# A change to a kernel

A Trainium2 kernel in Tile. Each change is traced through the code before it is run; then its result is given, and at the end why.

## The reference

~~~python
import math
import jax, jax.numpy as jnp
from jax import lax
import numpy as np
D_MODEL = 1024
BATCH = 1
SEQ = 512
DEPTH = 1
DEC_BATCH = 1
DEC_SEQ = 1024
PAST_LEN = 128
MIX_WIDTH = D_MODEL
HEAD_DIM = 64
N_HEADS = 8
N_KV = 2
GROUP = N_HEADS // N_KV
ATTN_WIDTH = N_HEADS * HEAD_DIM
CONV_CH = MIX_WIDTH - ATTN_WIDTH
CONV_K = 31
WINDOW = 128
BLOCK = 128
N_BUCKETS = 32
MAX_DISTANCE = 128
D_FF = 2816
FFN_CONV_K = 3
PROJ_WIDTH = ATTN_WIDTH + 2 * N_KV * HEAD_DIM + 2 * CONV_CH
EPS = 1e-6
NEG = -1e30
kernel_name = "hybrid_bidir_window_gqa_conformer_convffn"
def _rmsnorm(x, g):
    x32 = x.astype(jnp.float32)
    y = x32 * lax.rsqrt(jnp.mean(x32 * x32, axis=-1, keepdims=True) + EPS)
    return (y * g.astype(jnp.float32)).astype(x.dtype)
def _layernorm(x, g, b):
    x32 = x.astype(jnp.float32)
    mu = jnp.mean(x32, axis=-1, keepdims=True)
    xc = x32 - mu
    y = xc * lax.rsqrt(jnp.mean(xc * xc, axis=-1, keepdims=True) + EPS)
    return (y * g.astype(jnp.float32) + b.astype(jnp.float32)).astype(x.dtype)
def _dwconv(x, w, b):
    k = w.shape[0]
    pad = (k - 1) // 2
    y = lax.conv_general_dilated(
        x, w[:, None, :].astype(x.dtype), window_strides=(1,), padding=[(pad, pad)],
        dimension_numbers=("NWC", "WIO", "NWC"), feature_group_count=x.shape[-1])
    return y + b.astype(x.dtype)
def _t5_buckets(rel):
    nb = N_BUCKETS // 2
    ret = (rel > 0).astype(jnp.int32) * nb
    n = jnp.abs(rel)
    max_exact = nb // 2
    nf = jnp.maximum(n, 1).astype(jnp.float32)
    large = max_exact + (jnp.log(nf / max_exact) / math.log(MAX_DISTANCE / max_exact)
                         * (nb - max_exact)).astype(jnp.int32)
    large = jnp.minimum(large, nb - 1)
    return ret + jnp.where(n < max_exact, n, large)
def _band_bias(rel_bias):
    qi = jnp.arange(BLOCK, dtype=jnp.int32)[:, None]
    kj = jnp.arange(3 * BLOCK, dtype=jnp.int32)[None, :] - BLOCK
    rel = kj - qi
    vals = rel_bias.astype(jnp.float32)[_t5_buckets(rel)]
    vals = jnp.transpose(vals, (2, 0, 1)).reshape(N_KV, GROUP, BLOCK, 3 * BLOCK)
    band = jnp.abs(rel) <= WINDOW
    return vals, band
def _band_blocks(t, nb):
    b = t.shape[0]
    tp = jnp.pad(t, ((0, 0), (BLOCK, BLOCK), (0, 0), (0, 0))).reshape(b, nb + 2, BLOCK, N_KV, HEAD_DIM)
    return jnp.concatenate([tp[:, :-2], tp[:, 1:-1], tp[:, 2:]], axis=2)
def _window_attn(q, k, v, bias, band, sink):
    b, s, _ = q.shape
    nb = s // BLOCK
    qb = q.reshape(b, nb, BLOCK, N_KV, GROUP, HEAD_DIM)
    kb = _band_blocks(k.reshape(b, s, N_KV, HEAD_DIM), nb)
    vb = _band_blocks(v.reshape(b, s, N_KV, HEAD_DIM), nb)
    kpos = jnp.arange(nb)[:, None] * BLOCK + jnp.arange(3 * BLOCK)[None, :] - BLOCK
    kvalid = (kpos >= 0) & (kpos < s)
    mask = band[None] & kvalid[:, None, :]
    sc = jnp.einsum("bnqhgd,bnkhd->bnhgqk", qb, kb,
                    preferred_element_type=jnp.float32) * (HEAD_DIM ** -0.5)
    sc = sc + bias[None, None]
    sc = jnp.where(mask[None, :, None, None], sc, NEG)
    sk = sink.astype(jnp.float32).reshape(N_KV, GROUP, 1, 1)
    m = jnp.maximum(jnp.max(sc, axis=-1, keepdims=True), sk)
    p = jnp.exp(sc - m)
    denom = jnp.sum(p, axis=-1, keepdims=True) + jnp.exp(sk - m)
    p = (p / denom).astype(v.dtype)
    o = jnp.einsum("bnhgqk,bnkhd->bnqhgd", p, vb)
    return o.reshape(b, s, ATTN_WIDTH)
def _trunk(x, bias, band, norm_attn_g, w_in, attn_sink, conv_dw_w, conv_dw_b, conv_ln_g,
           conv_ln_b, w_out, norm_ffn_g, w_up, ffn_dw_w, ffn_dw_b, w_down, norm_final_g):
    kv_w = N_KV * HEAD_DIM
    for l in range(DEPTH):
        h = _rmsnorm(x, norm_attn_g[l])
        z = h @ w_in[l]
        q = z[..., :ATTN_WIDTH]
        k = z[..., ATTN_WIDTH:ATTN_WIDTH + kv_w]
        v = z[..., ATTN_WIDTH + kv_w:ATTN_WIDTH + 2 * kv_w]
        c0 = ATTN_WIDTH + 2 * kv_w
        ca = z[..., c0:c0 + CONV_CH]
        cb = z[..., c0 + CONV_CH:]
        a_out = _window_attn(q, k, v, bias, band, attn_sink[l])
        c = ca * jax.nn.sigmoid(cb)
        c = _dwconv(c, conv_dw_w[l], conv_dw_b[l])
        c = jax.nn.silu(_layernorm(c, conv_ln_g[l], conv_ln_b[l]))
        x = x + jnp.concatenate([a_out, c], axis=-1) @ w_out[l]
        h = _rmsnorm(x, norm_ffn_g[l])
        u = _dwconv(h @ w_up[l], ffn_dw_w[l], ffn_dw_b[l])
        x = x + (jax.nn.silu(u[..., :D_FF]) * u[..., D_FF:]) @ w_down[l]
    return _rmsnorm(x, norm_final_g)
def setup_inputs(seed: int = 0) -> dict:
    key = jax.random.key(seed)
    ks = jax.random.split(key, 20)
    f32 = jnp.float32
    nrm = lambda k, shape, scale: jax.random.normal(k, shape, f32) * scale
    return {
        "x_prompt": nrm(ks[0], (BATCH, SEQ, D_MODEL), 1.0),
        "x_sample": nrm(ks[1], (DEC_BATCH, DEC_SEQ, D_MODEL), 1.0),
        "rel_bias": nrm(ks[2], (N_BUCKETS, N_HEADS), 0.5),
        "norm_attn_g": 1.0 + nrm(ks[3], (DEPTH, D_MODEL), 0.02),
        "w_in": nrm(ks[4], (DEPTH, D_MODEL, PROJ_WIDTH), D_MODEL ** -0.5),
        "attn_sink": nrm(ks[5], (DEPTH, N_HEADS), 0.5),
        "conv_dw_w": nrm(ks[6], (DEPTH, CONV_K, CONV_CH), CONV_K ** -0.5),
        "conv_dw_b": nrm(ks[7], (DEPTH, CONV_CH), 0.02),
        "conv_ln_g": 1.0 + nrm(ks[8], (DEPTH, CONV_CH), 0.02),
        "conv_ln_b": nrm(ks[9], (DEPTH, CONV_CH), 0.02),
        "w_out": nrm(ks[10], (DEPTH, MIX_WIDTH, D_MODEL), MIX_WIDTH ** -0.5),
        "norm_ffn_g": 1.0 + nrm(ks[11], (DEPTH, D_MODEL), 0.02),
        "w_up": nrm(ks[12], (DEPTH, D_MODEL, 2 * D_FF), D_MODEL ** -0.5),
        "ffn_dw_w": nrm(ks[13], (DEPTH, FFN_CONV_K, 2 * D_FF), FFN_CONV_K ** -0.5),
        "ffn_dw_b": nrm(ks[14], (DEPTH, 2 * D_FF), 0.02),
        "w_down": nrm(ks[15], (DEPTH, D_FF, D_MODEL), D_FF ** -0.5),
        "norm_final_g": 1.0 + nrm(ks[16], (D_MODEL,), 0.02),
    }
def reference(x_prompt, x_sample, rel_bias, norm_attn_g, w_in, attn_sink, conv_dw_w, conv_dw_b,
              conv_ln_g, conv_ln_b, w_out, norm_ffn_g, w_up, ffn_dw_w, ffn_dw_b, w_down,
              norm_final_g):
    bias, band = _band_bias(rel_bias)
    y_prompt = _trunk(x_prompt, bias, band, norm_attn_g, w_in, attn_sink, conv_dw_w, conv_dw_b,
                      conv_ln_g, conv_ln_b, w_out, norm_ffn_g, w_up, ffn_dw_w, ffn_dw_b, w_down,
                      norm_final_g)
    y_sample = _trunk(x_sample, bias, band, norm_attn_g, w_in, attn_sink, conv_dw_w, conv_dw_b,
                      conv_ln_g, conv_ln_b, w_out, norm_ffn_g, w_up, ffn_dw_w, ffn_dw_b, w_down,
                      norm_final_g)
    return (y_prompt, y_sample)
_drawn_inputs = setup_inputs
def setup_inputs(seed=0):
    import zlib
    import numpy as np
    out = dict(_drawn_inputs(seed))
    spreads = {}
    factors = {'norm_attn_g': 5.847,
     'attn_sink': 8.0,
     'conv_dw_b': 13.579,
     'conv_ln_g': 20.672,
     'conv_ln_b': 20.55,
     'norm_ffn_g': 10.892,
     'ffn_dw_b': 11.234,
     'norm_final_g': 23.557}
    for name, (base, spread) in spreads.items():
        noise = np.random.default_rng([zlib.crc32(name.encode()), seed]).standard_normal(out[name].shape)
        drawn = base * np.exp(spread * noise) if base else spread * noise
        out[name] = __import__('jax').numpy.asarray(drawn.astype(out[name].dtype))
    for name, factor in factors.items():
        out[name] = (out[name] * factor).astype(out[name].dtype)
    return out
~~~

## The kernel

This version passes the check below. Parts that the changes do not touch are left out, as marked.

~~~python
from collections import deque
from contextlib import ExitStack
import concourse.bass as bass
import concourse.tile as tile
from concourse import mybir
from concourse._compat import with_exitstack
from concourse.masks import make_identity
F32 = mybir.dt.float32
F32R = mybir.dt.float32r
BF16 = mybir.dt.bfloat16
AF = mybir.ActivationFunctionType
ALU = mybir.AluOpType
P = 128
D = 1024
KC = D // P
NT = 512
HD = 64
NH = 8
NKV = 2
GRP = NH // NKV
ATT = NH * HD
CCH = 512
CK = 31
PAD = CK // 2
FF = 2816
NJ = FF // P
EPS = 1e-6
NEG = -1e30
QSCALE = HD ** -0.5
COL_K = ATT
COL_V = ATT + NKV * HD
# ... lines 32 to 39 stand in the diff
        for kind, (count, size) in classes.items():
            for i in range(count):
                self.free.append((f"{kind}{i}", size))
    def tile(self, shape, dt=F32, nbytes=4):
        need = nbytes
        for s in shape:
            need *= s
        fits = [s for s in self.free if s[1] >= need]
        if not fits:
            raise RuntimeError(f"no slot for {need} bytes")
        least = min(s[1] for s in fits)
        slot = next(s for s in fits if s[1] == least)
        self.free.remove(slot)
        self.n += 1
        return Held(self, slot, self.pool.tile([P] + list(shape), dt, tag=slot[0], name=f"{slot[0]}_{self.n}", bufs=1))
class Held:
    def __init__(self, slots, slot, t):
        self.slots, self.slot, self.t = slots, slot, t
    def __getitem__(self, i):
        return self.t[i]
    def __del__(self):
        self.slots.free.append(self.slot)
@with_exitstack
def tile_hybrid_encoder(ctx: ExitStack, tc: tile.TileContext, xs, rel_bias, norm_attn_g, w_in,
                        attn_sink, conv_dw_w, conv_dw_b, conv_ln_g, conv_ln_b, w_out, norm_ffn_g,
                        w_up, ffn_dw_w, ffn_dw_b, w_down, norm_final_g, onehot, outs):
    nc = tc.nc
    cst = ctx.enter_context(tc.tile_pool(name="cst", bufs=1))
    big = ctx.enter_context(tc.tile_pool(name="big", bufs=1))
# ... lines 69 to 75 stand in the diff
        return sb.tile(shape, dt)
    def sm(n):
        return sb.tile([n])
    def bank(pool=None):
        if pool is None:
            alone[0] += 1
            pool = (pa, pb, pa)[alone[0] % 3]
        return pool.tile([NT])
    GR = [dict(g=0, nN=1, nb=4, x=xs[0], o=outs[0], T=512), dict(g=1, nN=2, nb=8, x=xs[1], o=outs[1], T=1024)]
    ident = cst.tile([P, P], F32, name="ident")
    nhalf = cst.tile([P, 1], F32, name="nhalf")
# ... lines 87 to 89 left out
    def rstd_of(ss, n, out):
        nc.gpsimd.tensor_scalar(out, ss, 1.0 / n, EPS, op0=ALU.mult, op1=ALU.add)
        nc.gpsimd.tensor_tensor(out, out, nhalf[:], op=ALU.pow)
    def load_x(G, tt):
        x = sb.tile([D])
        nc.sync.dma_start(x[:], G["x"][tt * P:(tt + 1) * P, :])
        return x
    def chunk_raw(src, col):
        raw = sb.tile([KC, P])
        nc.sync.dma_start(raw[:], src[:, col:col + P].rearrange("(k p) c -> p k c", p=P))
        return raw
    def split(raw):
        shape = list(raw.t.shape[1:])
        hi, lo = sb.tile(shape, F32R), sb.tile(shape, F32R)
        nc.scalar.copy(hi[:], raw[:])
        nc.gpsimd.tensor_tensor(lo[:], raw[:], hi[:].bitcast(F32), op=ALU.subtract)
        return hi, lo
# ... lines 107 to 109 left out
    nconv = len(order)
# ... lines 111 to 115 left out
    raws, ws = {}, {}
    def want_raw(i):
        if i < nch and i not in raws and i not in ws:
            raws[i] = chunk_raw(w_in[0], order[i][2])
    def want_w(i):
        if i < nch and i not in ws:
            want_raw(i)
            ws[i] = split(raws.pop(i))
    xq = {0: [load_x(GR[0], tt) for tt in range(4)]}
    want_raw(0)
    make_identity(nc, ident)
    def rows_T(parts, out):
        r = sb.tile([P])
        n = 0
        for src, k in parts:
            nc.scalar.dma_start(r[n:n + k, :], src)
            n += k
        pt = bank()
        nc.tensor.transpose(pt[:, :n], r[:n, :], ident[:n, :n])
        nc.vector.tensor_copy(out, pt[:, :n])
# ... lines 136 to 139 left out
    gA, gF, cvb = vecs[:, 0:8], vecs[:, 8:16], vecs[:, 16:20]
    lng, lnb, fb = vecs[:, 20:24], vecs[:, 24:28], vecs[:, 28:72]
    def norm_in_place(x, k):
        ss, rs = sm(1), sm(1)
        junk = sb.tile([D], BF16, 2)
        if k % 2 == 0:
            nc.scalar.activation(junk[:], x[:], AF.Square, accum_out=ss[:])
        else:
            nc.vector.tensor_tensor_reduce(out=junk[:], in0=x[:], in1=x[:], scale=1.0, scalar=0.0,
                                           op0=ALU.mult, op1=ALU.add, accum_out=ss[:])
        rstd_of(ss[:], D, rs[:])
        nc.vector.tensor_scalar_mul(x[:], x[:], rs[:])
    def transposed(xn, g):
        h = []
        for kc in range(KC):
            pt = bank()
            for i in range(4):
                nc.tensor.transpose(pt[:, i * P:(i + 1) * P], xn[i][:, kc * P:(kc + 1) * P], ident[:])
            hi, lo = sb.tile([NT], F32R), sb.tile([NT], F32R)
            nc.scalar.activation(hi[:], pt[:], AF.Identity, scale=g[:, kc:kc + 1])
            nc.vector.scalar_tensor_tensor(lo[:], pt[:], g[:, kc:kc + 1], hi[:].bitcast(F32),
# ... lines 161 to 184 stand in the diff
            hi, lo = h[kc]
            nc.tensor.matmul(out, whi[:, kc, :], hi[:], start=(kc == 0), stop=False)
            nc.tensor.matmul(out, whi[:, kc, :], lo[:], start=False, stop=False)
            nc.tensor.matmul(out, wlo[:, kc, :], hi[:], start=False, stop=(kc == KC - 1))
# ... lines 189 to 194 stand in the diff
    pending, later, done = deque(), deque(), set()
    def conv_items(g, c, cp):
# ... lines 197 to 203 stand in the diff
            t = off[k]
# ... lines 205 to 215 stand in the diff
        yield cost
        k = 0
        for t in range(1, CK - noff):
            nc.vector.scalar_tensor_tensor(acc, cp[:, t:t + T], w(t), acc, op0=ALU.mult, op1=ALU.add)
            if t % 2 == 1 and k < noff:
                offload(k)
                k += 1
            yield cost
# ... lines 224 to 234 stand in the diff
            try:
                budget -= next(queue[0][1])
            except StopIteration:
                done.add(queue.popleft()[0])
    tanh_t, cpads, kt, vt = {}, {}, {}, {}
    def evac(kind, c, nt, src):
        g, n = (0, 0) if nt == 0 else (1, nt - 1)
        T = GR[g]["T"]
        cols = slice(n * NT, (n + 1) * NT)
        if kind == "cb":
            t = sb.tile([NT])
            nc.scalar.activation(t[:], src, AF.Tanh, scale=0.5)
            tanh_t[nt, c] = t
        elif kind == "ca":
            if n == 0:
                cp = sb.tile([T + 2 * PAD])
                nc.gpsimd.memset(cp[:, 0:PAD], 0.0)
                nc.gpsimd.memset(cp[:, PAD + T:2 * PAD + T], 0.0)
                cpads[g, c] = cp
            cp = cpads[g, c]
            nc.vector.scalar_tensor_tensor(cp[:, PAD + n * NT:PAD + (n + 1) * NT], tanh_t.pop((nt, c))[:], 1.0, src,
                                           op0=ALU.add, op1=ALU.mult)
        elif kind == "q":
            hi, lo = sb.tile([NT], F32R), sb.tile([NT], F32R)
            nc.scalar.activation(hi[:], src, AF.Identity, scale=QSCALE)
            nc.vector.scalar_tensor_tensor(lo[:], src, QSCALE, hi[:].bitcast(F32),
                                           op0=ALU.mult, op1=ALU.subtract)
            for e in range(2):
                for L, s in ((0, hi), (1, lo)):
                    nc.sync.dma_start(
                        qsd[nt][:, L * HD:(L + 1) * HD, 2 * c + e, :].rearrange("b p t -> p b t"),
                        s[e * HD:(e + 1) * HD, :].bitcast(F32).rearrange("p (b t) -> p b t", t=P))
        elif kind == "k":
            hi, lo = sb.tile([NT], F32R), sb.tile([NT], F32R)
            nc.scalar.copy(hi[:], src)
            nc.vector.tensor_tensor(lo[:], src, hi[:].bitcast(F32), op=ALU.subtract)
            for kv in range(NKV):
                if g == 0:
                    kt[0, kv] = [sb.tile([T], F32R) for _ in range(2)]
                for L, s in ((0, hi), (1, lo)):
                    src_k = s[kv * HD:(kv + 1) * HD, :].bitcast(F32)
                    if g == 0:
                        for half in range(2):
                            nc.sync.dma_start(kt[0, kv][L][half * HD:(half + 1) * HD, :].bitcast(F32), src_k)
                    else:
                        nc.sync.dma_start(ksd[:, kv, L, cols], src_k)
        else:
            vs = sb.tile([NT])
            nc.scalar.copy(vs[:], src)
            pt = bank(None if g == 0 else pb)
            for i in range(4):
                nc.tensor.transpose(pt[:, i * P:(i + 1) * P], vs[:, i * P:(i + 1) * P], ident[:])
            vh, vl = sb.tile([NT], F32R), sb.tile([NT], F32R)
            nc.scalar.copy(vh[:], pt[:])
            nc.vector.tensor_tensor(vl[:], pt[:], vh[:].bitcast(F32), op=ALU.subtract)
            if g == 0:
                vt[0] = (vh, vl)
            else:
                for L, v in ((0, vh), (1, vl)):
                    nc.sync.dma_start(vsd[:, n, L, :], v[:].bitcast(F32))
    h1 = {}
    def make_h1(nt):
# ... lines 297 to 303 stand in the diff
        proj(pp[:], ws[i], h1[nt])
        evac(kind, c, nt, pp[:])
        if kind == "ca" and nt != 1:
            g = 0 if nt == 0 else 1
            (pending, later)[g].append(((g, c), conv_items(g, c, cpads.pop((g, c)))))
        pump(budget)
    want_raw(1)
    make_h1(0)
    want_w(0)
    xq[1] = [load_x(GR[1], i) for i in range(4)]
    want_raw(2)
    want_w(1)
# ... lines 316 to 326 left out
    sinkb = cst.tile([P, NH], F32, name="sinkb")
    nc.scalar.dma_start(sinkb[:], attn_sink[0].partition_broadcast(P))
    nsink = cst.tile([P, NH], F32, name="nsink")
    nc.vector.tensor_scalar_mul(nsink[:], sinkb[:], -1.0)
    step(0, 0, 0.0)
    make_h1(1)
    step(1, 0, 0.0)
    want_w(2)
    xq[2] = [load_x(GR[1], 4 + i) for i in range(4)]
    step(2, 0, 4.5)
    step(0, 1, 4.5)
    make_h1(2)
    step(1, 1, 4.5)
    want_raw(3)
    step(0, 2, 4.5)
    ws.pop(0)
    want_w(3)
    step(1, 2, 4.5)
    ws.pop(1)
    step(2, 1, 4.5)
    step(2, 2, 4.5)
    ws.pop(2)
    def bias_to_dram():
        oh = sb.tile([NT])
        nc.scalar.dma_start(oh[:33, :], onehot)
        rb = cst.tile([33, NH], F32, name="rb")
        nc.scalar.dma_start(rb[:32, :], rel_bias)
        nc.vector.memset(rb[32:33, :], NEG)
        pbk = bank()
        nc.tensor.matmul(pbk[:NH, :], rb[:33, :], oh[:33, :], start=True, stop=True)
        bv = sb.tile([NT])
        nc.vector.tensor_copy(bv[:NH, :], pbk[:NH, :])
        bvd = dr.tile([NH, NT], F32, name="bvd")
        nc.scalar.dma_start(bvd[:], bv[:NH, :])
        d = dr.tile([P, NH, NT], F32, name="bbd")
# ... lines 362 to 364 left out
    for i in range(3, nconv):
        want_raw(i + 1)
        for nt in range(3):
            step(i, nt, 4.6)
            if nt == 0:
                want_w(i + 1)
        ws.pop(i)
    for i in range(nconv, nconv + 6):
        want_raw(i + 1)
        step(i, 0, 4.5)
        want_w(i + 1)
        ws.pop(i)
    h1.pop(0)
    bias = []
    b0 = bbd[:]
    def load_bias():
        for h in range(NH):
            bt = sb.tile([3 * P])
            nc.scalar.dma_start(bt[:], bass.AP(b0.tensor, b0.offset + h * NT + P - 1, [[NH * NT - 1, P], [1, 3 * P]]))
            bias.append(bt)
    load_bias()
# ... lines 386 to 397 stand in the diff
    def scores(u):
# ... lines 399 to 410 stand in the diff
        for j in range(GRP):
# ... lines 412 to 418 stand in the diff
                out=p[:, :nk], in0=sc[:, :nk], in1=bias[h][:, off:off + nk], scale=1.0,
                scalar=-3.0e38, op0=ALU.add, op1=ALU.max, accum_out=mx[:, j:j + 1])
            pr.append(p)
        nc.vector.scalar_tensor_tensor(negm[:], mx[:], -1.0, nsink[:, hs], op0=ALU.mult, op1=ALU.min)
        nc.vector.tensor_tensor(es[:], sinkb[:, hs], negm[:], op=ALU.add)
        for j in range(GRP):
            nc.scalar.activation(pr[j][:, :nk], pr[j][:, :nk], AF.Exp, bias=negm[:, j:j + 1],
                                 accum_out=den[:, j:j + 1])
        nc.scalar.activation(es[:], es[:], AF.Exp)
        nc.vector.tensor_tensor(den[:], den[:], es[:], op=ALU.add)
        nc.vector.reciprocal(den[:], den[:])
# ... lines 430 to 445 stand in the diff
        for n, k in enumerate(kts):
            pt = bank(pa)
            for j in range(GRP):
                nc.tensor.transpose(pt[:, j * P:(j + 1) * P], pr[j][:, n * P:(n + 1) * P], ident[:])
            hi, lo = sb.tile([NT], F32R), sb.tile([NT], F32R)
            nc.scalar.copy(hi[:], pt[:])
            nc.vector.tensor_tensor(lo[:], pt[:], hi[:].bitcast(F32), op=ALU.subtract)
            if n == 0:
                po = bank(pa)
            cs = slice((k % 4) * P, (k % 4 + 1) * P)
            vh, vl = (v[:, cs] for v in vt[nt0 + k // 4])
            last = n == len(kts) - 1
            nc.tensor.matmul(po[:], vh, hi[:], start=(n == 0), stop=False)
            nc.tensor.matmul(po[:], vl, hi[:], start=False, stop=False)
# ... lines 460 to 471 stand in the diff
        for c in range(4):
            nc.tensor.transpose(pt[:, c * P:(c + 1) * P], cv[:, c, :], ident[:])
        st, mv, rs = sm(6), sm(2), sm(1)
        nc.vector.bn_stats(st[:], pt[:])
        nc.vector.bn_aggr(mv[:], st[:])
        rstd_of(mv[:, 1:2], 1.0, rs[:])
        xh = sb.tile([CCH])
        nc.vector.tensor_scalar(xh[:], pt[:], mv[:, 0:1], rs[:], op0=ALU.subtract, op1=ALU.mult)
        p2 = bank(pb)
        for c in range(4):
            nc.tensor.transpose(p2[:, c * P:(c + 1) * P], xh[:, c * P:(c + 1) * P], ident[:])
        y, t = sb.tile([4, P]), sb.tile([4, P])
        for c in range(4):
            nc.scalar.activation(y[:, c, :], p2[:, c * P:(c + 1) * P], AF.Identity,
# ... lines 486 to 508 stand in the diff
                x1[i] = x
            else:
                nc.sync.dma_start(x1d[b], x[:])
            ss = sm(1)
# ... lines 513 to 530 stand in the diff
            for L in range(2):
                for half in range(2):
                    nc.sync.dma_start(kt[1, kv][L][half * HD:(half + 1) * HD, :].bitcast(F32), ksd[:, kv, L, :])
        for n in range(2):
            vt[1 + n] = (sb.tile([NT], F32R), sb.tile([NT], F32R))
# ... lines 536 to 576 stand in the diff
        if k not in x1:
            x1[k] = sb.tile([D])
            nc.sync.dma_start(x1[k][:], x1d[k - 4])
    def make_h2(g, n, keep):
        ts = []
        for i in range(n * 4, n * 4 + 4):
            k = i if g == 0 else 4 + i
            a = sb.tile([D])
            if keep:
                load_x1(k)
                src = x1[k]
            else:
                src = a
# ... lines 590 to 596 stand in the diff
        if k < len(seq):
            upr[k, half] = chunk_raw(w_up[0], half * FF + seq[k][1] * P)
    def want_up(k, half):
        if k < len(seq):
            upw[k, half] = split(upr.pop((k, half)))
    def want_dn_raw(k):
        j = seq[k][1]
        dnr[k] = []
        for n in range(2):
            raw = sb.tile([NT])
            nc.sync.dma_start(raw[:], w_down[0, j * P:(j + 1) * P, n * NT:(n + 1) * NT])
            dnr[k].append(raw)
    def split_dn(k):
        return [split(r) for r in dnr.pop(k)]
    def up_half(k, half):
        G, j = seq[k]
        g, nN = G["g"], G["nN"]
        w = upw.pop((k, half))
        pu = []
        for n in range(nN):
            pu.append(bank(pa))
            proj(pu[n][:], w, h2[g, n])
        f = half * NJ + j
        w = lambda t: fw[:, t * 44 + f:t * 44 + f + 1]
        us = []
        def tap(u, c0, c1, src, t):
            nc.vector.scalar_tensor_tensor(u[:, c0:c1], src, w(t), u[:, c0:c1], op0=ALU.mult, op1=ALU.add)
        for n in range(nN):
            u = sb.tile([NT])
            nc.scalar.activation(u[:], pu[n][:], AF.Identity, scale=w(1), bias=fb[:, f:f + 1])
            tap(u, 1, NT, pu[n][:, 0:NT - 1], 0)
            if n > 0:
                tap(u, 0, 1, pu[n - 1][:, NT - 1:NT], 0)
            tap(u, 0, NT - 1, pu[n][:, 1:NT], 2)
            if n < nN - 1:
                tap(u, NT - 1, NT, pu[n + 1][:, 0:1], 2)
            us.append(u)
        return us
    def gate(ug, uv):
        gs = []
        for a, b in zip(ug, uv):
            t = sb.tile([NT])
            nc.scalar.activation(t[:], a[:], AF.Tanh, scale=0.5)
            nc.vector.scalar_tensor_tensor(t[:], t[:], 1.0, a[:], op0=ALU.add, op1=ALU.mult)
            nc.vector.tensor_tensor(t[:], t[:], b[:], op=ALU.mult)
            hi, lo = sb.tile([NT], F32R), sb.tile([NT], F32R)
            nc.scalar.copy(hi[:], t[:])
            nc.gpsimd.tensor_tensor(lo[:], t[:], hi[:].bitcast(F32), op=ALU.subtract)
            gs.append((hi, lo))
        return gs
    def down(G, parts, fin):
        base = 4 * G["g"]
        for tt in range(G["nb"]):
            acc = x1[base + tt]
            c = slice((tt % 4) * P, (tt % 4 + 1) * P)
            for n in range(2):
                pd = down_bank()
                s = slice(n * NT, (n + 1) * NT)
                for x, (gs, wd) in enumerate(parts):
                    hi, lo = gs[tt // 4]
                    wh, wl = wd[n]
                    nc.tensor.matmul(pd[:], hi[:, c], wh[:], start=(x == 0), stop=False)
                    nc.tensor.matmul(pd[:], hi[:, c], wl[:], start=False, stop=False)
                    nc.tensor.matmul(pd[:], lo[:, c], wh[:], start=False, stop=(x == len(parts) - 1))
                nc.vector.tensor_tensor(acc[:, s], pd[:], acc[:, s], op=ALU.add)
            if fin is not None:
                ss, rs = sm(1), sm(1)
                o = sb.tile([D])
                nc.scalar.activation(o[:], acc[:], AF.Square, accum_out=ss[:])
                rstd_of(ss[:], D, rs[:])
                nc.vector.scalar_tensor_tensor(o[:], acc[:], rs[:], fin[:], op0=ALU.mult, op1=ALU.mult)
                nc.sync.dma_start(G["o"][tt * P:(tt + 1) * P, :], o[:])
                x1.pop(base + tt)
    pe_, turn = [], [0]
    def down_bank():
# ... lines 672 to 693 stand in the diff
            h2.pop((G["g"], n))
        fin = sb.tile([D])
        nc.scalar.dma_start(fin[:], norm_final_g.partition_broadcast(P))
        parts = [(x, split_dn(kk)) for x, kk in prev]
        prev.clear()
        down(G, parts, fin)
    for half in range(2):
        want_up_raw(0, half)
    for half in range(2):
# ... lines 703 to 745 stand in the diff
        load_x1(k)
    for k in range(NJ, 2 * NJ):
        ffn_step(k)
    ffn_end(GR[1])
_NAMES = ["x_prompt", "x_sample", "rel_bias", "norm_attn_g", "w_in", "attn_sink", "conv_dw_w",
          "conv_dw_b", "conv_ln_g", "conv_ln_b", "w_out", "norm_ffn_g", "w_up", "ffn_dw_w",
          "ffn_dw_b", "w_down", "norm_final_g"]
def _window_onehot(np):
    oh = np.zeros((33, 512), np.float32)
    edges = (8, 12, 16, 23, 32, 46, 64, 91)
    for i in range(511):
# ... lines 757 to 784 left out
~~~

## The check

Each version is built for the chip and then run in the instruction-level simulator with its race detector on. The run must end, and the outputs must be finite and agree with the reference within bounds. A version can fail by a data race, a semaphore race, a deadlock, NaN or inf, wrong values, a read of memory that it has not written, or a refusal by the build. The simulator fills memory that was never written with NaN and refuses most reads of bytes that still belong to an earlier tile. Tile gives a tile its slot at its first write; tiles of one tag take their slots in the order in which the code first writes them, while other ready work may be reordered; a deadlock over slots is found when the kernel is built. The race detector takes semaphore waits and drains, with what follows from them, as order. Queue order serves between TensorE's matmuls and transposes, except in the row-tile case below; on another engine it does not order a compute instruction's write after an earlier compute instruction's read, whatever the distance. It also counts as data races, when nothing orders them, two engines on one PSUM bank and 32-partition quadrant, reads included; two matmuls from different row tiles of one tiling mode into one bank and quadrant; and two Pool instructions in which different Q7 cores both read or both write the same 16 partitions, the cores being counted from each operand's start partition. A wait on an engine's compute instruction covers its earlier compute instructions. Most reads of SBUF or PSUM bytes last written under another tensor's name are refused, padding included.

## Change 1, to the kernel above

~~~diff
--- before.py
+++ after.py
@@ -32,8 +32,13 @@
 COL_CA = ATT + 2 * NKV * HD
 COL_CB = COL_CA + CCH
 NOFF = (0, 8)
-UN = [0, 0, 1, 1, 1, 0, 1, 1, 1, 0, 1, 1]
-PF = 6.0
+UN = [1, 1, 1, 1, 2, 2]
+PB = 3.0
+PC = 8.0
+PF = 3.5
+U0 = 3
+WOJ = 6
+KEEP = set(range(12))
 class Slots:
     def __init__(self, pool, classes):
         self.pool, self.free, self.n = pool, [], 0
@@ -69,7 +74,7 @@
     dr = ctx.enter_context(tc.tile_pool(name="dr", bufs=1, space=bass.MemoryType.DRAM))
     ps = ctx.enter_context(tc.tile_pool(name="ps", bufs=1, space=bass.MemoryType.PSUM))
     psc_pool = tc.alloc_tile_pool(name="psc", bufs=1, space=bass.MemoryType.PSUM)
-    sb = Slots(big, dict(q=(31, 4096), c=(4, 4224), h=(29, 2048), d=(2, 2176), s=(32, 64)))
+    sb = Slots(big, dict(q=(15, 4096), c=(4, 4224), h=(61, 2048), d=(2, 2176), s=(32, 64)))
     pa, pb = Slots(ps, dict(a=(4, 2048))), Slots(ps, dict(b=(2, 2048)))
     alone = [0]
     def t4(shape, dt=F32):
@@ -161,24 +166,6 @@
                                            op0=ALU.mult, op1=ALU.subtract)
             h.append((hi, lo))
         return h
-    class Pair:
-        def __init__(self, t, n):
-            self.t, self.n = t, n
-        def __getitem__(self, i):
-            return self.t[:, self.n, :]
-    def transposed4(xn, g):
-        h = []
-        for kc in range(KC):
-            pt = bank()
-            for i in range(4):
-                nc.tensor.transpose(pt[:, i * P:(i + 1) * P], xn[i][:, kc * P:(kc + 1) * P], ident[:])
-            hl = sb.tile([2, NT], F32R)
-            hi, lo = Pair(hl, 0), Pair(hl, 1)
-            nc.scalar.activation(hi[:], pt[:], AF.Identity, scale=g[:, kc:kc + 1])
-            nc.vector.scalar_tensor_tensor(lo[:], pt[:], g[:, kc:kc + 1], hi[:].bitcast(F32),
-                                           op0=ALU.mult, op1=ALU.subtract)
-            h.append((hi, lo))
-        return h
     def proj(out, w, h):
         whi, wlo = w
         for kc in range(KC):
@@ -189,6 +176,7 @@
     qsd = [dr.tile([4, P, NH, P], F32, name=f"qsd{i}") for i in range(3)]
     vsd = dr.tile([P, 2, 2, NT], F32, name="vsd")
     ksd = dr.tile([HD, NKV, 2, 1024], F32, name="ksd")
+    catd = dr.tile([8, P, 2, 4 * P], F32, name="catd")
     cvd = [dr.tile([P, 4, G["T"]], F32, name=f"cvd{G['g']}") for G in GR]
     x1d = dr.tile([8, P, D], F32, name="x1d")
     rs2 = cst.tile([P, 12], F32, name="rs2")
@@ -197,7 +185,7 @@
         T = GR[g]["T"]
         w = lambda t: cvw[:, t * 4 + c:t * 4 + c + 1]
         cost = 0.13 + T / 960.0
-        pacc = sb.tile([T])
+        pacc = [sb.tile([NT]) for _ in range(T // NT)]
         noff = NOFF[g]
         off = list(range(CK - noff, CK))
         def offload(k):
@@ -205,11 +193,11 @@
             for n in range(T // NT):
                 a, e = n * NT, (n + 1) * NT
                 if k == 0:
-                    nc.scalar.activation(pacc[:, a:e], cp[:, t + a:t + e], AF.Identity, scale=w(t))
+                    nc.scalar.activation(pacc[n][:], cp[:, t + a:t + e], AF.Identity, scale=w(t))
                 else:
                     pr = sb.tile([NT])
                     nc.scalar.activation(pr[:], cp[:, t + a:t + e], AF.Identity, scale=w(t))
-                    nc.gpsimd.tensor_tensor(pacc[:, a:e], pacc[:, a:e], pr[:], op=ALU.add)
+                    nc.gpsimd.tensor_tensor(pacc[n][:], pacc[n][:], pr[:], op=ALU.add)
         hold = psc_pool.tile([P, 2 * NT], F32, tag="c", name=f"cv_{g}_{c}", bufs=1)
         acc = hold[:, :T]
         nc.vector.tensor_scalar(acc, cp[:, 0:T], w(0), cvb[:, c:c + 1], op0=ALU.mult, op1=ALU.add)
@@ -224,11 +212,13 @@
         while k < noff:
             offload(k)
             k += 1
-        if noff:
-            nc.vector.tensor_tensor(pacc[:], acc, pacc[:], op=ALU.add)
-        else:
-            nc.scalar.copy(pacc[:], acc)
-        nc.sync.dma_start(cvd[g][:, c, :], pacc[:])
+        for n, p in enumerate(pacc):
+            cols = slice(n * NT, (n + 1) * NT)
+            if noff:
+                nc.vector.tensor_tensor(p[:], acc[:, cols], p[:], op=ALU.add)
+            else:
+                nc.scalar.copy(p[:], acc[:, cols])
+            nc.sync.dma_start(cvd[g][:, c, cols], p[:])
         yield cost
     def pump(budget, queue=pending):
         while queue and budget > 0:
@@ -297,7 +287,7 @@
         xt = xq.pop(nt)
         for k, x in enumerate(xt):
             norm_in_place(x, k)
-        h1[nt] = (transposed if nt == 0 else transposed4)(xt, gA)
+        h1[nt] = transposed(xt, gA)
     def step(i, nt, budget):
         kind, c, col = order[i]
         pp = bank(None if i < nconv + 6 else pb)
@@ -386,12 +376,13 @@
     blocks = [(G, b) for G in GR for b in range(G["nb"])]
     NB = len(blocks)
     qt, cats, units = {}, {}, {}
-    def load_q(i):
-        if i < NB and i not in qt:
-            q = sb.tile([NH, P], F32R)
+    def load_q(u):
+        if u < 2 * NB and u not in qt:
+            q = sb.tile([GRP, P], F32R)
+            i, kv = divmod(u, 2)
             nt, b = divmod(i, 4)
-            nc.sync.dma_start(q[:].bitcast(F32), qsd[nt][b])
-            qt[i] = q
+            nc.sync.dma_start(q[:].bitcast(F32), qsd[nt][b, :, kv * GRP:(kv + 1) * GRP, :])
+            qt[u] = q
     def window(i):
         G, b = blocks[i]
         return [k for k in (b - 1, b, b + 1) if 0 <= k < G["nb"]]
@@ -399,12 +390,13 @@
         if u >= 2 * NB:
             return
         i, kv = divmod(u, 2)
-        load_q(i)
+        load_q(u)
+        load_q(u + 1)
         G, b = blocks[i]
         kts = window(i)
         k0, nk = kts[0] * P, len(kts) * P
         off = (kts[0] - b + 1) * P
-        q = qt[i]
+        q = qt.pop(u)
         mx, negm, den, es = sm(GRP), sm(GRP), sm(GRP), sm(GRP)
         hs = slice(kv * GRP, (kv + 1) * GRP)
         pr = []
@@ -412,7 +404,7 @@
             h = kv * GRP + j
             sc = bank(pa)
             for L in range(2):
-                nc.tensor.matmul(sc[:, :nk], q[:, h, :], kt[G["g"], kv][L][:, k0:k0 + nk],
+                nc.tensor.matmul(sc[:, :nk], q[:, j, :], kt[G["g"], kv][L][:, k0:k0 + nk],
                                  start=(L == 0), stop=(L == 1))
             p = sb.tile([3 * P])
             nc.vector.tensor_tensor_reduce(
@@ -430,16 +422,15 @@
         for j in range(GRP):
             nc.scalar.activation(pr[j][:, :nk], pr[j][:, :nk], AF.Identity, scale=den[:, j:j + 1])
         units[u] = pr
-        if kv == 1:
-            qt[i] = None
-    def cat_of(i):
-        if i not in cats:
-            cats[i] = (sb.tile([KC, P], F32R), sb.tile([KC, P], F32R))
-        return cats[i]
+    def cat_of(i, part):
+        if (i, part) not in cats:
+            cats[i, part] = (sb.tile([4, P], F32R), sb.tile([4, P], F32R))
+        return cats[i, part]
     def values(u):
         i, kv = divmod(u, 2)
+        G, b = blocks[i]
         kts = window(i)
-        cat = cat_of(i)
+        cat = cat_of(i, 0)
         pr = units.pop(u)
         nt0 = 0 if i < 4 else 1
         po = None
@@ -460,12 +451,20 @@
             nc.tensor.matmul(po[:], vh, lo[:], start=False, stop=last)
         rows = slice(kv * HD, (kv + 1) * HD)
         src = po[rows, :].rearrange("p (j t) -> p j t", t=P)
-        nc.scalar.copy(cat[0][rows, 0:4, :], src)
-        nc.vector.tensor_tensor(cat[1][rows, 0:4, :], src, cat[0][rows, 0:4, :].bitcast(F32),
+        nc.scalar.copy(cat[0][rows, :, :], src)
+        nc.vector.tensor_tensor(cat[1][rows, :, :], src, cat[0][rows, :, :].bitcast(F32),
                                 op=ALU.subtract)
+        if kv == 1 and G["g"] == 1:
+            cat = cats.pop((i, 0))
+            for L in range(2):
+                nc.sync.dma_start(catd[b, :, L, :].rearrange("p (j t) -> p j t", t=P), cat[L][:].bitcast(F32))
+    def load_cat(i):
+        cats[i, 0] = (sb.tile([4, P], F32R), sb.tile([4, P], F32R))
+        for L in range(2):
+            nc.sync.dma_start(cats[i, 0][L][:].bitcast(F32), catd[blocks[i][1], :, L, :].rearrange("p (j t) -> p j t", t=P))
     def conv_norm(i):
         G, b = blocks[i]
-        cat = cat_of(i)
+        cat = cat_of(i, 1)
         cv = sb.tile([4, P])
         nc.sync.dma_start(cv[:], cvd[G["g"]][:, :, b * P:(b + 1) * P])
         pt = bank(pb)
@@ -486,23 +485,22 @@
                                  scale=lng[:, c:c + 1], bias=lnb[:, c:c + 1])
         nc.scalar.activation(t[:], y[:], AF.Tanh)
         nc.vector.scalar_tensor_tensor(t[:], t[:], 1.0, y[:], op0=ALU.add, op1=ALU.mult)
-        nc.scalar.copy(cat[0][:, 4:8, :], t[:])
-        nc.vector.tensor_tensor(cat[1][:, 4:8, :], t[:], cat[0][:, 4:8, :].bitcast(F32), op=ALU.subtract)
-    xr, x1 = {}, {}
-    KEEP = {0, 1, 2, 3, 11}
+        nc.scalar.copy(cat[0][:], t[:])
+        nc.vector.tensor_tensor(cat[1][:], t[:], cat[0][:].bitcast(F32), op=ALU.subtract)
+    xr, x1, wo = {}, {}, {}
     def out_half(i, n, pool):
         G, b = blocks[i]
-        cat = cats[i]
-        if n == 0:
+        if i not in xr:
             xr[i] = load_x(G, b)
         x = xr[i]
         po = pool.tile([NT])
         s = slice(n * NT, (n + 1) * NT)
         for kc in range(KC):
-            wh, wl = (w[:, s] for w in wo[kc])
-            nc.tensor.matmul(po[:], cat[0][:, kc, :], wh, start=(kc == 0), stop=False)
-            nc.tensor.matmul(po[:], cat[0][:, kc, :], wl, start=False, stop=False)
-            nc.tensor.matmul(po[:], cat[1][:, kc, :], wh, start=False, stop=(kc == KC - 1))
+            wh, wl = wo[kc, n]
+            ch, cl = (t[:, kc % 4, :] for t in cats[i, kc // 4])
+            nc.tensor.matmul(po[:], ch, wh[:], start=(kc == 0), stop=False)
+            nc.tensor.matmul(po[:], ch, wl[:], start=False, stop=False)
+            nc.tensor.matmul(po[:], cl, wh[:], start=False, stop=(kc == KC - 1))
         nc.vector.tensor_tensor(x[:, s], po[:], x[:, s], op=ALU.add)
         if n == 1:
             if i in KEEP:
@@ -513,18 +511,18 @@
             junk = sb.tile([D], BF16, 2)
             nc.scalar.activation(junk[:], x[:], AF.Square, accum_out=ss[:])
             rstd_of(ss[:], D, rs2[:, i:i + 1])
-            cats.pop(i)
+            cats.pop((i, 0)), cats.pop((i, 1))
             xr.pop(i)
-    wo = []
-    def load_wo(kc):
-        raw = sb.tile([D])
+    def load_wo(kc, n):
+        raw = sb.tile([NT])
+        s = slice(n * NT, (n + 1) * NT)
         if kc < 4:
             for kv in range(NKV):
                 r0 = (kv * GRP + kc) * HD
-                nc.sync.dma_start(raw[kv * HD:(kv + 1) * HD, :], w_out[0, r0:r0 + HD, :])
+                nc.sync.dma_start(raw[kv * HD:(kv + 1) * HD, :], w_out[0, r0:r0 + HD, s])
         else:
-            nc.sync.dma_start(raw[:], w_out[0, kc * P:(kc + 1) * P, :])
-        wo.append(split(raw))
+            nc.sync.dma_start(raw[:], w_out[0, kc * P:(kc + 1) * P, s])
+        wo[kc, n] = split(raw)
     def load_kv():
         for kv in range(NKV):
             kt[1, kv] = [sb.tile([1024], F32R) for _ in range(2)]
@@ -536,41 +534,39 @@
             for L in range(2):
                 nc.sync.dma_start(vt[1 + n][L][:].bitcast(F32), vsd[:, n, L, :])
     u = 0
-    for s_ in range(12):
+    for s_ in range(6):
         i = nconv + 6 + s_
         want_raw(i + 1)
         for _ in range(UN[s_]):
             if u == 0:
                 scores(0)
-            load_q((u + 2) // 2)
             if u < 7:
                 scores(u + 1)
             values(u)
             u += 1
-        step(i, 1 + s_ // 6, 3.0)
+        step(i, 1, PB)
         want_w(i + 1)
         ws.pop(i)
-        if s_ == 5:
-            h1.pop(1)
-        if 6 <= s_ < 10:
-            load_wo(s_ - 6)
+    h1.pop(1)
+    pump(1e9)
+    kt.clear(), vt.clear(), qt.clear(), bias.clear()
+    for s_ in range(6):
+        i = nconv + 12 + s_
+        want_raw(i + 1)
+        if s_ < 4:
+            for kc in range(4):
+                load_wo((s_ % 2) * 4 + kc, s_ // 2)
+            conv_norm(s_)
+        step(i, 2, 0.0)
+        want_w(i + 1)
+        ws.pop(i)
+        if 2 <= s_:
+            out_half(s_ - 2, 0, pb)
+        if s_ >= 3:
+            out_half(s_ - 3, 1, pb)
+        pump(PC, later)
     h1.pop(2)
-    pump(1e9)
-    for kc in range(4, KC):
-        load_wo(kc)
-    conv_norm(0)
-    conv_norm(1)
-    while u < 8:
-        if u < 7:
-            scores(u + 1)
-        values(u)
-        u += 1
-    kt.clear(), vt.clear(), bias.clear(), qt.clear()
-    for i in range(4):
-        if i + 2 < 4:
-            conv_norm(i + 2)
-        out_half(i, 0, pb)
-        out_half(i, 1, pb)
+    out_half(3, 1, pb)
     wo.clear()
     h2 = {}
     def load_x1(k):
@@ -590,7 +586,7 @@
                 nc.sync.dma_start(a[:], x1d[k - 4])
             nc.vector.tensor_scalar_mul(a[:], src[:], rs2[:, k:k + 1])
             ts.append(a)
-        h2[g, n] = transposed4(ts, gF)
+        h2[g, n] = transposed(ts, gF)
     seq = [(G, j) for G in GR for j in range(NJ)]
     upr, upw, dnr, accs = {}, {}, {}, {}
     def want_up_raw(k, half):
@@ -672,22 +668,30 @@
         turn[0] += 1
         return (pb if not pe_ or turn[0] % 2 else pe_[0]).tile([NT])
     prev = []
-    def ffn_step(k):
+    def ffn_step(k, extra=()):
         G, j = seq[k]
         g = G["g"]
+        extra = list(extra)
         want_up_raw(k + 1, 1)
         ug = up_half(k, 0)
         want_up(k + 1, 0)
         want_dn_raw(k)
+        if extra:
+            extra.pop(0)()
         if g == 0:
             pump(PF, later)
         uv = up_half(k, 1)
         want_up_raw(k + 2, 0)
         want_up(k + 1, 1)
         gs = gate(ug, uv)
-        if prev and j not in (0, NJ - 1):
-            gp, kp = prev.pop()
-            down(G, [(gp, split_dn(kp))], None)
+        if extra:
+            extra.pop(0)()
+        if g == 0:
+            pump(PF, later)
+        if len(prev) == 2 - g and j not in (0, NJ - 1):
+            parts = [(x, split_dn(kk)) for x, kk in prev]
+            prev.clear()
+            down(G, parts, None)
         prev.append((gs, k))
     def ffn_end(G):
         for n in range(G["nN"]):
@@ -703,43 +707,38 @@
         want_up(0, half)
     want_up_raw(1, 0)
     make_h2(0, 0, True)
+    load_kv()
+    load_bias()
     for k in range(NJ):
-        if k == NJ - 2:
-            pump(1e9, later)
-            load_bias()
-            load_kv()
+        ex = []
+        u = k - U0 + 8
+        if u == 8:
             scores(8)
-        if k == NJ - 1:
-            scores(9)
-        ffn_step(k)
+        if 8 <= u < 24:
+            def one(u=u):
+                scores(u + 1)
+            ex = [one, lambda u=u: values(u)]
+        if u >= 24:
+            if u == 24:
+                kt.clear(), vt.clear(), qt.clear(), bias.clear()
+            for m in range(WOJ * (u - 24), min(16, WOJ * (u - 23))):
+                load_wo(m // 2, m % 2)
+        ffn_step(k, ex)
+    pump(1e9, later)
     psc_pool.release()
     psd = ctx.enter_context(tc.tile_pool(name="psd", bufs=1, space=bass.MemoryType.PSUM, reuse_waits="tile"))
     pe_.append(Slots(psd, dict(e=(2, 2048))))
-    scores(10)
     conv_norm(4)
-    values(8)
+    load_cat(4)
     ffn_end(GR[0])
-    for kc in range(4):
-        load_wo(kc)
-    scores(11)
-    values(9)
-    for kc in range(4, KC):
-        load_wo(kc)
-    outs_q = deque()
-    normed = 5
-    for u in range(10, 2 * NB):
-        i, kv = divmod(u, 2)
-        load_q((u + 3) // 2)
-        scores(u + 2)
-        if kv == 0:
-            conv_norm(i)
-        values(u)
-        if i >= 5:
-            out_half(i - 1, kv, pe_[0])
-    kt.clear(), vt.clear(), qt.clear(), bias.clear()
-    make_h2(1, 0, False)
-    out_half(NB - 1, 0, pe_[0])
-    out_half(NB - 1, 1, pe_[0])
+    for i in range(4, NB):
+        if i + 1 < NB:
+            conv_norm(i + 1)
+            load_cat(i + 1)
+        if i == 8:
+            make_h2(1, 0, False)
+        for n in range(2):
+            out_half(i, n, pe_[0])
     wo.clear()
     make_h2(1, 1, True)
     for k in range(4, 8):
~~~

### Trace

1. The diff, hunk by hunk.
- Constants: `UN` has six entries (sum 8), `PB`, `PC`, `U0`, `WOJ` are new, `PF` goes 6.0→3.5, and `KEEP = set(range(12))`.
- Classes: `q` 31→15, `h` 29→61.
- `transposed4` goes; h1 and h2 are all 2048-byte hi/lo tiles.
- `catd` is new DRAM; `pacc` becomes a list of `[NT]` tiles.
- `load_q` loads half a block per unit; `cats` is keyed `(i, part)`; `load_cat` is new.
- `out_half` and `load_wo` use `wo[kc, n]`; the old local `KEEP = {0, 1, 2, 3, 11}` goes.
- The projection, attention and output loops are reordered; `ffn_step` takes `extra`; group 1's attention moves into the group 0 FFN loop, and its outputs follow `ffn_end(GR[0])`.

2. Class bytes: 31·4096 + 29·2048 = 186368 before, 15·4096 + 61·2048 = 186368 after. SBUF space is unchanged.

3. Do slots run out in the first phase? With three h1 sets, 48 h slots are held. Tanh tiles (up to 3), one `pacc`, and `kt`/`vt` of group 0 (6) plus evacuation temporaries stay within the other 13. In the q class, three weight pairs and four x tiles make 10, plus at most two spilled group 0 cpads. No exhaustion shows.

4. The attention phase at u=6: h1 of nt 1 and 2 (32), kt 4, vt 2, bias 8, units 6 and 7 (8), cats 8, one q, hi/lo up to 4, one possible pacc: 68. Seven spill past h=61 into d and q. True q demand is about 3 to 5. Total capacity is 61+2+15=78, so it fits.

5. The phase with `load_wo`: at s_=3 inside `conv_norm(3)` there are h1[2] 16, cats 16, wo 32, pacc 2 and temporaries cv, xh, y, t: 70. q demand is ws 2, raw 1, xr 1: 4. The sum is 74 of 78, the four c slots still belonging to group 1 cpads. It fits.

6. Does the prefetch `load_q(u + 1)` read unwritten DRAM? At s_=5, u=6, `scores(7)` calls `load_q(8)`, reading `qsd[1][0, :, 0:4, :]`, which q chunks c=0 and 1 write. Five of the six nt=1 steps have been issued. The order list is left out, so the last chunk's kind is unseen; nothing printed shows a fault. That tile is dropped by `qt.clear()` and reloaded at `scores(8)`, after all steps. `scores(23)` asks for 24, which `u < 2 * NB` stops.

7. Weights against outputs: `load_wo((s_ % 2) * 4 + kc, s_ // 2)` loads n=0, kc 0–3 at s_=0; n=0, kc 4–7 at 1; n=1, kc 0–3 at 2; n=1, kc 4–7 at 3. `out_half(0, 0)` first runs at s_=2 and `out_half(0, 1)` at s_=3. The last, `out_half(3, 1)`, follows the loop. Each weight precedes its read.

8. Convolutions: `pump(1e9)` ends the pending queue before `conv_norm(0)` reads `cvd[0]`. `later` is emptied before `psc_pool.release()` and `conv_norm(4)`. The two queues never hold the single `tag="c"` PSUM tile together, because pending is empty before `pump(PC, later)`. The split pacc writes both 512-column halves, including the g=0 path by `nc.scalar.copy`. This closes.

9. `catd`: `values(u)` with kv=1 writes `catd[b, :, L, :]` for b 0..7 (u=9, ..., 23, at k=4, ..., 18). Both row halves of cat are written first. `load_cat(i)` reads `blocks[i][1]`, the same b, after the loop. Shapes are [P, 4, 128] on both sides, and Tile tracks the DRAM tile. Every byte has a writer.

10. FFN loop: at k=3, u=8: `scores(8)`, then `one` issues `scores(9)`, then `values(8)`. At k=18, u=23: `scores(24)` returns, then `values(23)`. At k=19..21 `load_wo` gets m 0–5, 6–11, 12–15, all 16. The lambdas bind u by default argument. The q peak is x1 4, kt 4, up-weights and raws 6: 14 of 15. The h count at k=21 is h2 16, wo 32 and 11 others: 59 of 61. It fits.

11. Who now writes `x1d`? At n=1, `out_half` has `if i in KEEP:` → `x1[i] = x`, else `nc.sync.dma_start(x1d[b], x[:])`. Formerly i=4..10 took the else branch. Now `KEEP` is 0..11 and i runs only over 0..11, so the else branch is never taken. No other printed line writes `x1d`.

12. Who reads it? `load_x1(k)` reads `x1d[k - 4]` only if k is not in x1. For k 4..11 that is false once `out_half` has run, so those reads vanish. `make_h2(g, n, keep)` differs: with keep false it sets `src = a` and issues `nc.sync.dma_start(a[:], x1d[k - 4])`, whatever x1 holds.

13. The call: at i == 8 the new loop issues `make_h2(1, 0, False)`. Its i runs 0..3, k = 4..7, so four DMAs read `x1d[0]` to `x1d[3]`, each [128, 1024]. Could x1[4..7], which are live, serve instead? They sit in the dict, but this branch does not look there. The tile named x1d has no write before or after the read. Then `nc.vector.tensor_scalar_mul(a[:], src[:], rs2[:, k:k + 1])` uses those bytes, and h2[1, 0] feeds every group 1 FFN projection. `rs2[:, 4:8]` itself is written by `out_half` 4..7, so only the data operand is missing.

14. Remaining: `make_h2(1, 1, True)` uses x1[8..11], written by `out_half`. Its four `a` tiles on top of 8 x1 and 5 up tiles need 17 large slots; 15 q and the four c freed with the cpads serve. PSUM: a 4 banks, b 2, then psc 2 or psd 2, eight in all; psd opens after the release.

15. Weighing: slot counts are tight in places but fit, and the reordering keeps writes before reads in the printed lines. The `x1d` read is certain on every schedule: group 1's first half takes its residual from a DRAM tile nobody writes. It should be met as a read of never-written memory; NaN in the sample output would be the same fault seen later.

Verdict before the run: it reads memory that it has not written, or goes out of bounds (chance of passing: 3 in 100).

### Result

The version produced NaN or inf.

~~~text
NonfiniteError: x1d_107 has 131072 nan elements, 100%
~~~

## Trying a fix

Steps 11 to 13 found it. The message's `x1d_107` is the DRAM tile `x1d`; its 131072 NaN elements are one unwritten [128, 1024] block, read by `make_h2(1, 0, False)`. With `KEEP` full, `x1[4]` to `x1[7]` hold the data, so that call must take `keep` true.

~~~diff
--- before.py
+++ after.py
@@ -737,5 +737,5 @@
             load_cat(i + 1)
         if i == 8:
-            make_h2(1, 0, False)
+            make_h2(1, 0, True)
         for n in range(2):
             out_half(i, n, pe_[0])
~~~

With `keep` true, `load_x1(k)` finds `x1[4]` to `x1[7]` already present, and the scaling reads those finished tiles; no executed line then touches `x1d`. Slots do not grow: four `a` tiles, four live x1 tiles and about five up-projection tiles need 13 of 15 q slots, as before. What remains is a later fault or race that the NaN stop hid, perhaps in the reordered attention; nothing printed points to one. Chance of passing: 87 in 100.

The patched version passed the check.

The pass confirms that the first half of group 1 can take the input of its FFN norm from x1[4] to x1[7] in the slots at hand; it was not run on a chip. The fault is cured, with no part of the change given up. The forecast's 13 q slots recount as 4 + 4 + 5. What is left, `keep` false in `make_h2` and the fallback in `load_x1`, still names an unwritten DRAM tile, but no call reaches it.

## Why change 1 failed

The deciding rule is that a read needs a writer on the path taken; it comes from the code, and the NaN fill is the checker's. Before the change, `KEEP = {0, 1, 2, 3, 11}` protected the call: blocks 4 to 10 took the else branch and wrote `x1d[0]` to `x1d[6]`. A chip would be harmed too (not run): the DMA would fetch whatever DRAM held into the FFN input of group 1's first half.

The trace in hindsight. The verdict named the right fault and a failing run, though it classed the failure as a read of unwritten memory where the result is classed as NaN or inf. Steps 11 to 13 decided it. Step 13 goes too far only in saying that `h2[1, 0]` feeds every group 1 FFN projection: `proj(pu[n][:], w, h2[g, n])` uses it for n=0 alone. Step 15 expected NaN in the sample output as a later sight of the fault; it was reported at the DRAM tile itself. Step 15 is wrong to call the missing data the residual: `down` adds to `acc = x1[base + tt]`, which was kept on chip, and only the input of the FFN norm came from `x1d`. Step 8 is wrong to give group 0 two halves: there T is 512, so `pacc` is one tile. The recounted totals hold: 186368 bytes on both sides, 68 tiles at u=6, 70 h tiles and 4 q tiles at s_=3. Step 6 touches the left-out order list and says so. The patched version passes with the same slots, queues and `catd` traffic, so the doubts over space, the `load_q(u + 1)` prefetch and the convolution order are settled for the checker.

To carry over. When a change widens the set of tiles kept on chip, and so removes the writes of their DRAM spill buffer, check every reader of that buffer, including those chosen by a literal flag at the call rather than by the set.
